# A change to a kernel

A Trainium2 kernel in Tile. Each change is traced through the code before it is run; then its result is given, and at the end why.

## The inputs

From the reference program:

~~~python
D_MODEL = 1024
BATCH = 1
SEQ = 1024
DEPTH = 2
DEC_BATCH = 8
DEC_SEQ = 1
PAST_LEN = 8192
PAGE_SIZE = 128
N_CONV_LAYERS = (DEPTH + 1) // 2
N_SSM_LAYERS = DEPTH // 2
CONV_WIDTH = 31
EXPAND = 2
D_INNER = EXPAND * D_MODEL
HEAD_DIM_SSM = 64
N_HEADS_SSM = D_INNER // HEAD_DIM_SSM
N_GROUPS_SSM = 8
HEADS_PER_GROUP = N_HEADS_SSM // N_GROUPS_SSM
D_STATE = 128
SSM_CONV_WIDTH = 4
SSM_CONV_DIM = D_INNER + 2 * N_GROUPS_SSM * D_STATE
SSM_IN_DIM = D_INNER + SSM_CONV_DIM + N_HEADS_SSM
CHUNK = 128
D_FF = ((8 * D_MODEL // 3 + 255) // 256) * 256
PLE_DIM = 256
EPS = 1e-6
kernel_name = "hybrid_conformer_mamba2_decode_step"
~~~

The reference program's inputs, by name, type and shape:

~~~text
x_prompt: float32 [1, 1024, 1024]
x_sample: float32 [8, 1, 1024]
p_prompt: float32 [2, 1, 1024, 256]
p_sample: float32 [2, 8, 1, 256]
state_conv_mixer: float32 [1, 8, 30, 1024]
state_ssm: float32 [1, 8, 32, 64, 128]
state_ssm_conv: float32 [1, 8, 3, 4096]
g_mix: float32 [2, 1024]
g_ffn: float32 [2, 1024]
g_ple: float32 [2, 1024]
g_final: float32 [1024]
cv_w_pw1: float32 [1, 1024, 2048]
cv_b_pw1: float32 [1, 2048]
cv_w_dw: float32 [1, 31, 1024]
cv_b_dw: float32 [1, 1024]
cv_ln_g: float32 [1, 1024]
cv_ln_b: float32 [1, 1024]
cv_w_pw2: float32 [1, 1024, 1024]
cv_b_pw2: float32 [1, 1024]
ssm_w_in: float32 [1, 1024, 6176]
ssm_w_conv: float32 [1, 4, 4096]
ssm_b_conv: float32 [1, 4096]
ssm_dt_bias: float32 [1, 32]
ssm_a_log: float32 [1, 32]
ssm_d: float32 [1, 32]
ssm_norm_g: float32 [1, 2048]
ssm_w_out: float32 [1, 2048, 1024]
ffn_w_gate: float32 [2, 1024, 2816]
ffn_w_up: float32 [2, 1024, 2816]
ffn_w_down: float32 [2, 2816, 1024]
ple_w_proj: float32 [2, 256, 1024]
ple_w_gate: float32 [2, 1024, 1024]
~~~

## The kernel

This version passes the check below. Parts that the changes do not touch are left out, as marked.

~~~python
from contextlib import ExitStack
from itertools import chain
import concourse.bass as bass
import concourse.tile as tile
from concourse import mybir
from concourse._compat import with_exitstack
F32 = mybir.dt.float32
F32R = mybir.dt.float32r
AF = mybir.ActivationFunctionType
ALU = mybir.AluOpType
AX = mybir.AxisListType
PSUM = bass.MemoryType.PSUM
DRAM = bass.MemoryType.DRAM
P = 128
D = 1024
KT = D // P
SEQ = 1024
NS = 8
T = SEQ + NS
DFF = 2816
CW = 31
NH = 32
# ... lines 23 to 28 stand in the diff
NF = DFF // P
FF_CHUNKS = (4, 4, 4, 4, 3, 3)
EPS = 1e-6
TAPPED = ()
SCALED_LATER = (0, 1, 2)
FILL = (2, 4, 4)
BANDS = (1, 2, 3)
WEB = 6
LOWG = ()
BANDED = tuple(m for m in range(KT) if m not in TAPPED)
VEC = {}
def _vec(name, n):
    VEC[name] = (sum(v[1] for v in VEC.values()), n)
for _name, _n in (("g_mix", 16), ("g_ffn", 16), ("g_ple", 16), ("g_final", 8), ("b_pw1", 16),
                  ("b_dw", 8), ("ln_g", 8), ("ln_b", 8), ("b_pw2", 8),
# ... lines 44 to 47 left out
def trunk_kernel(ctx: ExitStack, tc: tile.TileContext, I, O):
    nc = tc.nc
    V, S, G, TE = nc.vector, nc.scalar, nc.gpsimd, nc.tensor
    const = ctx.enter_context(tc.tile_pool(name="const", bufs=1))
    wp = ctx.enter_context(tc.tile_pool(name="wp", bufs=2))
    up = ctx.enter_context(tc.tile_pool(name="up", bufs=1, side="right"))
    dram = ctx.enter_context(tc.tile_pool(name="scr", bufs=1, space=DRAM))
    proj_d = [dram.tile([KT, P, T], F32, name=f"proj{i}") for i in range(2)]
    h_d = [dram.tile([KT, P, T], F32, name=f"h_d{i}") for i in range(2)]
    hid_d = [[dram.tile([P, T], F32, name=f"hid{i}_{f}") for f in range(NF)] for i in range(2)]
    r_d = dram.tile([KT, P, T], F32, name="r_d")
    y_d = [dram.tile([P, SEQ], F32, name=f"y_d{k}") for k in range(16)]
    ac_d = dram.tile([256 * P], F32, name="ac_d")
    bc_d = [dram.tile([NS * 256], F32, name=f"bc_d{g}") for g in range(NG)]
    vec = const.tile([P, NVEC], F32, name="vec")
    ident = const.tile([P, P], F32, name="ident")
    umask = const.tile([P, P], F32, name="umask")
    far = const.tile([P, P], F32, name="far")
    lraw = const.tile([P, P], F32, name="lraw")
    ones = const.tile([P, P], F32, name="ones")
    mean = const.tile([P, P], F32, name="mean")
    eps = const.tile([P, 1], F32, name="eps")
    V.memset(ones, 1.0)
    V.memset(mean, 1.0 / D)
# ... lines 72 to 77 stand in the diff
        nc.sync.dma_start(out=ident, in_=I["ident"])
        nc.sync.dma_start(out=umask, in_=I["umask"])
        nc.sync.dma_start(out=lraw, in_=I["lmask"])
        S.activation(out=far, in_=lraw, func=AF.Copy, scale=1e30)
    def col(name, i, n=1):
        o = VEC[name][0] + i
        return vec[:, o:o + n]
    def phases(t):
        v = t.rearrange("p (o c) -> p o c", c=PH)
        return v[:, :, :P], v[:, :, P]
    def as32(t):
        return t.bitcast(F32)
    def split(raw, hi, lo, scale=None, eng=V):
        if scale is None:
            S.activation(out=hi, in_=raw, func=AF.Copy)
            eng.tensor_tensor(out=lo, in0=raw, in1=as32(hi), op=ALU.subtract)
        else:
            S.activation(out=hi, in_=raw, func=AF.Copy, scale=scale)
            V.scalar_tensor_tensor(out=lo, in0=raw, scalar=scale, in1=as32(hi), op0=ALU.mult, op1=ALU.subtract)
    def slab(src, n, extra=None, bufs=2):
        raw = wp.tile([P, 1024], F32, name="wraw", tag="wraw")
        if extra is None:
            hi = wp.tile([P, 1024], F32R, name="whi", tag="whi")
            lo = wp.tile([P, 1024], F32R, name="wlo", tag="wlo")
        else:
            hi = extra.tile([P, 1024], F32R, name="xhi", tag="xhi", bufs=bufs)
            lo = extra.tile([P, 1024], F32R, name="xlo", tag="xlo", bufs=bufs)
        nc.sync.dma_start(out=raw[:, :n], in_=src)
        split(raw[:, :n], hi[:, :n], lo[:, :n])
        return hi[:, :n], lo[:, :n]
# ... lines 108 to 111 left out
    def product(out, w, m, xs, o, n):
        wh, wl = w
        k = len(xs)
        for i, (xh, xl) in enumerate(xs):
            mm3(out, wh[:, i, m:m + P], wl[:, i, m:m + P], xh[:, o:o + n], xl[:, o:o + n], i == 0, i == k - 1)
    def kview(w, k):
        return tuple(a.rearrange("p (k m) -> p k m", k=k) for a in w)
    queue = []
    def later(k, fn):
        queue.append([k, fn])
# ... lines 122 to 129 left out
    def behind(ins, *others):
        for x in others:
            tc.add_manual_dep(ins.ins, x.ins.name,
                              mybir.DependencyInfo(mybir.DependencyClass.NoSync, mybir.DependencyReason.DATA))
        return ins
    npool = []
    stats = []
    def open_norms(pool):
        npool[:] = [pool]
        stats[:] = [pool.tile([P, T], F32, name=f"stat{i}") for i in range(3)]
    class Norm:
        def __init__(self, ps):
            self.ps = ps
            self.acc = stats[0]
            stats[1], stats[2] = stats[2], stats[1]
            self.rstd = stats[1]
            self.seen = set()
            self.tail = None
        def add(self, x, o, n, eng=G, square=None):
            if square is not None:
                if o not in self.seen:
                    self.seen.add(o)
                    return square.tensor_tensor(out=self.acc[:, o:o + n], in0=x, in1=x, op=ALU.mult)
                sq = npool[0].tile([P, 384], F32, name="sq", tag="sq", bufs=2)
                square.tensor_tensor(out=sq[:, :n], in0=x, in1=x, op=ALU.mult)
            elif o not in self.seen:
                self.seen.add(o)
                return S.activation(out=self.acc[:, o:o + n], in_=x, func=AF.Square)
            else:
                sq = npool[0].tile([P, 384], F32, name="sq", tag="sq", bufs=2)
                self.squared = S.activation(out=sq[:, :n], in_=x, func=AF.Square)
            return eng.tensor_tensor(out=self.acc[:, o:o + n], in0=self.acc[:, o:o + n], in1=sq[:, :n], op=ALU.add)
        def add_last(self, x, n):
            sq = npool[0].tile([P, 384], F32, name="sq", tag="sq", bufs=2)
            S.activation(out=sq[:, :n], in_=x, func=AF.Square)
            self.tail = sq[:, :n]
        def finish(self, o, n):
            st = self.ps.tile([P, 512], F32, name="st", tag="st", bufs=1)
            TE.matmul(st[:, :n], lhsT=mean, rhs=self.acc[:, o:o + n], start=True, stop=self.tail is None)
            if self.tail is not None:
                TE.matmul(st[:, :n], lhsT=mean, rhs=self.tail, start=False, stop=True)
                self.tail = None
            r = self.rstd[:, o:o + n]
            root = S.activation(out=r, in_=st[:, :n], func=AF.Sqrt, bias=eps)
            return root, V.reciprocal(out=r, in_=r)
    def utile(k, dtype=F32R):
        return up.tile([P, T], dtype, name="u", tag="ua" if k < 4 else "ub", bufs=KT)
    U = [(utile(k), utile(k)) for k in range(KT)]
    def scaled_split(x, g, rstd, u, o, n, eng=V):
        uh, ul = u
        t = npool[0].tile([P, 384], F32, name="un", tag="un", bufs=2)
        V.scalar_tensor_tensor(out=t[:, :n], in0=x[:, o:o + n], scalar=g, in1=rstd[:, o:o + n],
                               op0=ALU.mult, op1=ALU.mult)
        split(t[:, :n], uh[:, o:o + n], ul[:, o:o + n], eng=eng)
    def ple_load(i, pt, stage, blocks=BLK, ks=(0, 1)):
        for o, n in blocks:
            for k in ks:
                raw = stage(k, o, n)
                nc.sync.dma_start(out=raw, in_=I["p"][i, k, :, o:o + n])
                split(raw, pt[k][0][:, o:o + n], pt[k][1][:, o:o + n])
    def ple_products(pool, ps, i, pt, tag, halves=(0, 1), w=None):
        for s in halves:
            w = w or kview(slab(I["w_proj"][i, s], 1024), 2)
            for mm in range(4):
                m = 4 * s + mm
                stg = pool.tile([P, T], F32, name="pstg", tag=tag, bufs=3 if tag == "v" else 2)
                for o, n in BLK:
                    a = ps.tile([P, 512], F32, name="a", tag="mm")
                    product(a[:, :n], w, mm * P, pt, o, n)
                    S.activation(out=stg[:, o:o + n], in_=a[:, :n], func=AF.Copy)
                nc.scalar.dma_start(out=proj_d[i][m], in_=stg)
                yield
            w = None
    OPS = ("B11", "B21", "T2", "T1", "T3", "T4", "B22")
    class Entry:
        def __init__(self, i, ps, xe):
            self.i, self.ps, self.xe = i, ps, xe
            self.rest = ExitStack()
            self.np = self.rest.enter_context(tc.tile_pool(name=f"fn{i}", bufs=1, side="right", reuse_waits="tile"))
            hb = self.rest.enter_context(tc.tile_pool(name=f"fb{i}", bufs=1, side="right", reuse_waits="tile"))
            self.tp = self.rest.enter_context(tc.tile_pool(name=f"ft{i}", bufs=1, side="right", reuse_waits="tile"))
            self.first = ExitStack()
            ha = self.first.enter_context(tc.tile_pool(name=f"fa{i}", bufs=1, side="right", reuse_waits="tile"))
            self.h = [[p.tile([P, HT], F32, name=f"h{x}{m}") for m in range(KT)] for x, p in (("b", hb), ("a", ha))][::-1]
            self.rstd = [None, None]
            self.acc = [None, None]
            self.X = [{}, {}]
        def add(self, j, m, b):
            i = self.i
            o = QT * b
            x = self.h[j][m][:, o:o + QT]
# ... lines 221 to 234 stand in the diff
                TE.matmul(st[:, :QT], lhsT=mean, rhs=self.acc[j][:, o:o + QT], start=True, stop=True)
                r = self.rstd[j][:, o:o + QT]
                S.activation(out=r, in_=st[:, :QT], func=AF.Sqrt, bias=eps)
                V.reciprocal(out=r, in_=r)
        def slot(self, j, op, x):
            if j == 0 and op != "T4":
                return self.xe.tile([P, T], F32R, name=f"x{op}{x}", tag="xe", bufs=12)
            if j == 0:
                tag = "ua"
            else:
                tag = "ua" if op in ("B11", "B21", "T2") else "ub"
            return up.tile([P, T], F32R, name=f"x{op}{x}", tag=tag, bufs=KT)
        def prepare(self, j):
            i, h, r = self.i, self.h[j], self.rstd[j]
            def scaled(name, k0):
                t = self.tp.tile([P, 4, HT], F32, name=name)
                for k in range(4):
                    V.scalar_tensor_tensor(out=t[:, k], in0=h[k0 + k], scalar=col("g_ffn", 8 * i + k0 + k), in1=r,
                                           op0=ALU.mult, op1=ALU.mult)
                return t[:, :, :QT], t[:, :, QT:]
            def operand(op, src):
                hi, lo = (self.slot(j, op, x).rearrange("p (k t) -> p k t", k=4) for x in "hl")
                split(src, hi, lo)
                self.X[j][op] = hi, lo
            b11, b12 = scaled("b1", 0)
            operand("B11", b11)
            b21, b22 = scaled("b2", 4)
            operand("B21", b21)
            V.tensor_tensor(out=b11, in0=b12, in1=b11, op=ALU.subtract)
            t2 = self.tp.tile([P, 4, QT], F32, name="t2")
            V.tensor_tensor(out=t2, in0=b22, in1=b11, op=ALU.subtract)
            operand("T2", t2)
            operand("T1", b11)
            V.tensor_tensor(out=b12, in0=b22, in1=b12, op=ALU.subtract)
            operand("T3", b12)
            V.tensor_tensor(out=b21, in0=b21, in1=t2, op=ALU.subtract)
            operand("T4", b21)
            operand("B22", b22)
    STEPS7 = (("A", "A11", "B11"), ("B", "A12", "B21"), ("A", "S2", "T2"), ("C", "S1", "T1"),
              ("A", "S3", "T3"), ("A", "A22", "T4"), ("C", "S4", "B22"))
    def gate_up(i, entry, ps):
        with ExitStack() as stack:
            def sub(name):
                return stack.enter_context(tc.tile_pool(name=f"{name}{i}", bufs=1, reuse_waits="tile"))
            def weights(f, pool):
                rg = wp.tile([P, 1024], F32, name="wraw", tag="wraw")
                ru = wp.tile([P, 1024], F32, name="wraw", tag="wraw")
                nc.sync.dma_start(out=rg, in_=I["w_gate"][i, f])
                nc.sync.dma_start(out=ru, in_=I["w_up"][i, f])
                W = {}
                def put(names, src, p, tag):
                    n = 512 * len(names)
                    hi, lo = (p.tile([P, n], F32R, name=f"{tag}{x}", tag=f"{tag}{x}") for x in "hl")
                    split(src, hi, lo)
                    for q, name in enumerate(names):
                        W[name] = tuple(t[:, 512 * q:512 * q + 512].rearrange("p (k m) -> p k m", k=4) for t in (hi, lo))
                hi, lo = wp.tile([P, 1024], F32R, name="whi", tag="whi"), wp.tile([P, 1024], F32R, name="wlo", tag="wlo")
                split(rg, hi, lo)
                for q, name in enumerate(("A11", "A12")):
                    W[name] = tuple(t[:, 512 * q:512 * q + 512].rearrange("p (k m) -> p k m", k=4) for t in (hi, lo))
# ... lines 295 to 298 left out
                V.tensor_tensor(out=s2, in0=s1, in1=rg[:, :512], op=ALU.subtract)
                put(("S2", "S1"), sa, pool, "wa")
                V.tensor_tensor(out=s3, in0=rg[:, :512], in1=ru[:, :512], op=ALU.subtract)
                V.tensor_tensor(out=s4, in0=rg[:, 512:], in1=s2, op=ALU.subtract)
# ... lines 303 to 305 left out
            def units(us):
                state = [dict() for _ in us]
                for bank_, a, x in STEPS7:
                    for (f, j, W), d in zip(us, state):
                        if bank_ not in d:
                            d[bank_] = ps.tile([P, 512], F32, name=f"p{bank_}", tag="mm")[:, :QT]
# ... lines 312 to 316 left out
                        xh, xl = entry.X[j][x]
# ... lines 318 to 321 left out
            def evict(f, j, d, a):
                pool = small[j % len(small)]
                def e(name):
                    return pool.tile([P, QT], F32, name=name)
# ... lines 326 to 328 left out
                elif a == "A12":
                    s = d["s1"] = e("s1")
                    V.tensor_tensor(out=s, in0=d["B"], in1=d["p1"], op=ALU.add)
                    S.activation(out=s, in_=s, func=AF.Silu)
# ... lines 333 to 339 left out
                elif a == "A22":
                    d["hid"] = pool.tile([P, HT], F32, name="hid")
                    V.tensor_tensor(out=d["hid"][:, :QT], in0=d["A"], in1=d["s1"], op=ALU.mult)
                elif a == "S4":
                    s = d["u2"]
                    V.tensor_tensor(out=s, in0=d["C"], in1=s, op=ALU.add)
                    S.activation(out=s, in_=s, func=AF.Silu)
                    V.tensor_tensor(out=d["hid"][:, QT:], in0=s, in1=d["u3"], op=ALU.mult)
                    nc.sync.dma_start(out=hid_d[i][f][:, HT * j:HT * j + HT], in_=d["hid"])
# ... lines 349 to 351 left out
            entry.finish(1)
            entry.prepare(1)
            units([(0, 0, W)])
            units([(0, 1, W)])
            entry.rest.close()
            pools.append(sub("gb"))
            small.append(sub("gf"))
# ... lines 359 to 361 left out
    def ffn(i, entry, ps, xs):
        gate_up(i, entry, ps)
        xs.close()
        hs = ExitStack()
        open_norms(hs.enter_context(tc.tile_pool(name=f"np{i}f", bufs=1, side="right", reuse_waits="tile")))
        hpool = hs.enter_context(tc.tile_pool(name=f"hp{i}f", bufs=1, side="right", reuse_waits="tile"))
        h = [hpool.tile([P, T], F32, name=f"h{m}") for m in range(KT)]
        with tc.tile_pool(name=f"ffn{i}", bufs=2, reuse_waits="tile") as pool:
            starts = [sum(FF_CHUNKS[:c]) for c in range(len(FF_CHUNKS))]
            last = len(FF_CHUNKS) - 1
            def hidden(c):
                out = []
                for f in range(starts[c], starts[c] + FF_CHUNKS[c]):
                    raw = pool.tile([P, T], F32, name="hraw", tag="hraw")
                    nc.sync.dma_start(out=raw, in_=hid_d[i][f])
                    hl = [pool.tile([P, T], F32R, name="hh", tag="hh", bufs=6) if c == last else
                          up.tile([P, T], F32R, name="hh", tag="ub" if c % 2 else "ua", bufs=KT) for _ in "hl"]
                    split(raw, *hl)
                    out.append(tuple(hl))
                return out
            def down(c, s, extra=None):
                k = FF_CHUNKS[c]
                o0 = starts[c] * P * D + s * P * k * 256
                src = I["w_down"][i, o0:o0 + P * k * 256].rearrange("(p x) -> p x", p=P)
                return kview(slab(src, k * 256, extra), k)
            def add_down(w, mm, m, hid, o, n):
                a = ps.tile([P, 512], F32, name="a", tag="mm")
                product(a[:, :n], w, mm * P, hid, o, n)
# ... lines 390 to 392 left out
            for m in range(KT):
                nc.sync.dma_start(out=h[m], in_=h_d[i][m])
            for c in range(last):
                for s in range(4):
                    w = down(c, s)
                    for mm in range(2):
                        for o, n in BLK:
                            add_down(w, mm, 2 * s + mm, hid, o, n)
# ... lines 401 to 404 left out
            with tc.tile_pool(name=f"ffx{i}", bufs=2, reuse_waits="tile") as xp:
                norm = Norm(ps)
                ws = []
                for o, n in BLK:
                    for m in range(KT):
                        if o == 0 and m % 2 == 0:
                            ws.append(down(last, m // 2, xp if m >= 4 else None))
                        add_down(ws[m // 2], m % 2, m, hid, o, n)
                        norm.add(h[m][:, o:o + n], o, n)
                        split(h[m][:, o:o + n], u[m][0][:, o:o + n], u[m][1][:, o:o + n],
                              scale=col("g_ple", 8 * i + m))
                    later(4, lambda o=o, n=n: norm.finish(o, n))
        return h, hs, u, norm.rstd
    def grouped(xp, weight, emit, after, cut=4):
        for ms in (range(cut), range(cut, KT)):
            ws = {}
            for o, n in BLK:
                for m in ms:
                    if o == 0:
                        ws[m] = kview(slab(weight(m), 1024, xp if m - ms[0] >= 2 else None, len(ms) - 2), KT)
                    emit(m, ws[m], o, n)
# ... lines 426 to 428 left out
    def ple(i, h, nu, rstd2, ps, after):
        with tc.tile_pool(name=f"pleg{i}", bufs=2, reuse_waits="tile") as pool:
            norm = Norm(ps)
            def emit(m, w, o, n):
                pj = pool.tile([P, 384], F32, name="pj", tag="pj", bufs=3)
                nc.sync.dma_start(out=pj[:, :n], in_=proj_d[i][m, :, o:o + n])
                a = ps.tile([P, 512], F32, name="a", tag="mm")
                product(a[:, :n], w, 0, nu, o, n)
# ... lines 437 to 441 left out
                if o != BLK[-1][0] or m < KT - 1:
                    norm.add(h[m][:, o:o + n], o, n, V)
                else:
                    behind(S.activation(out=warm[:, :1], in_=warm[:, 1:], func=AF.Sqrt), x, norm.squared)
                    norm.add_last(h[m][:, o:o + n], n)
            def done(o, n):
                def run():
                    norm.finish(o, n)
                    after(norm.rstd, o, n)
                later(1, run)
            grouped(pool, lambda m: I["w_pgate"][i, m], emit, done, 2)
    l1a = None
    ps0 = ExitStack()
    ps = ps0.enter_context(tc.tile_pool(name="ps0", bufs=7, space=PSUM, reuse_waits="tile"))
    hp = ExitStack()
    open_norms(hp.enter_context(tc.tile_pool(name="np0", bufs=1, side="right", reuse_waits="tile")))
    hpool = hp.enter_context(tc.tile_pool(name="hp0", bufs=1, side="right", reuse_waits="tile"))
    h = [hpool.tile([P, T], F32, name=f"h{m}") for m in range(KT)]
    with tc.tile_pool(name="l0", bufs=2, reuse_waits="tile") as pool:
        norm = Norm(ps)
        def load_x(o, n):
            for m in range(KT):
                nc.sync.dma_start(out=h[m][:, o:o + n], in_=I["x"][m, :, o:o + n])
# ... lines 465 to 467 left out
        def ready(b):
            o, n = BLK[b]
            for m in range(KT):
                if b in SCALED_LATER:
                    split(h[m][:, o:o + n], U[m][0][:, o:o + n], U[m][1][:, o:o + n], scale=col("g_mix", m))
                else:
                    scaled_split(h[m], col("g_mix", m), norm.rstd, U[m], o, n)
        def pw1_weights(m):
            return [kview(slab(I["w_pw1"][i], 1024), KT) for i in (m, m + KT)]
        with tc.tile_pool(name="ple0", bufs=2, reuse_waits="tile") as pp:
            pt = [(pp.tile([P, T], F32R, name="ph", tag="ph"), pp.tile([P, T], F32R, name="pl", tag="pl"))
                  for _ in range(2)]
            praw = [pp.tile([P, T], F32, name="praw", tag="praw") for _ in range(2)]
            w0 = [wp.tile([P, 1024], F32, name="wraw", tag="wraw")] + \
                [pp.tile([P, 1024], F32R, name=f"w{x}", bufs=1) for x in "hl"]
            for k in range(2):
                hf = slice(512 * k, 512 * k + 512)
                nc.sync.dma_start(out=w0[0][:, hf], in_=I["w_proj"][0, 0, :, hf])
                split(*(t[:, hf] for t in w0))
                ple_load(0, pt, lambda k, o, n: praw[k][:, o:o + n], BLK[:1], (k,))
            ple_load(0, pt, lambda k, o, n: praw[k][:, o:o + n], BLK[1:])
            nc.sync.dma_start(out=vec, in_=I["vec"])
            load_x(*BLK[0])
            w1 = pw1_weights(0)
            for b in BLK[1:]:
                load_x(*b)
            for _ in ple_products(pp, ps, 0, pt, "pstg", (0,), kview(w0[1:], 2)):
                pass
            squares(*BLK[0])
            if 0 not in SCALED_LATER:
                norm.finish(*BLK[0])
            ready(0)
        cs = pool.tile([P, T], F32, name="cs", tag="cs", bufs=1)
# ... lines 501 to 504 left out
        with tc.tile_pool(name="conv", bufs=2, reuse_waits="tile") as cp:
            def pw1(m, out, w=None):
                wa, wg = w or pw1_weights(m)
                v = cp.tile([P, T], F32, name="v", tag="v", bufs=3)
                out.append(v)
                for i, (o, n) in enumerate(BLK):
                    a = ps.tile([P, 512], F32, name="a", tag="mm")
                    product(a[:, :n], wa, 0, U, o, n)
                    b = ps.tile([P, 512], F32, name="b", tag="mm")
                    product(b[:, :n], wg, 0, U, o, n)
                    if i in SCALED_LATER:
                        r = norm.rstd[:, o:o + n]
# ... lines 517 to 523 left out
                    S.activation(out=g[:, :n], in_=s[:, :n], func=AF.Sigmoid, bias=col("b_pw1", KT + m))
                    V.scalar_tensor_tensor(out=v[:, o:o + n], in0=t[:, :n], scalar=col("b_pw1", m), in1=g[:, :n],
                                           op0=ALU.add, op1=ALU.mult)
                    yield
                S.activation(out=st[:, m, :, CW - 1], in_=phases(v)[1], func=AF.Copy)
            def conv(m, v):
                vo = phases(v)[0]
                V.tensor_copy(out=vlast[:, m].rearrange("p (b o) -> p o b", o=8), in_=vo[:, :, P - 4:P])
                c = h[m]
                cv, c8 = phases(c)
                taps(m, vo, cv)
                if m not in TAPPED:
                    bands(m, c)
                pr = cp.tile([P, NS, CW], F32, name="pr", tag="pr", bufs=1)
                wv = col("w_dw", CW * m, CW).unsqueeze(1).broadcast_to([P, NS, CW])
                V.tensor_tensor(out=pr, in0=st[:, m], in1=wv, op=ALU.mult)
                V.tensor_reduce(out=c8, in_=pr, axis=AX.X, op=ALU.add)
                V.tensor_scalar(out=c8, in0=c8, scalar1=col("b_dw", m), scalar2=None, op0=ALU.add)
# ... lines 542 to 548 stand in the diff
            def taps(m, vo, cv):
                S.activation(out=cv, in_=vo, func=AF.Identity, scale=col("w_dw", CW * m + CW - 1), bias=col("b_dw", m))
                for d in range(1, CW):
                    e, f = divmod(d, 8)
                    w = col("w_dw", CW * m + CW - 1 - d)
                    parts = []
                    if e not in BANDS or m in TAPPED:
                        parts.append((cv[:, f:, e:], vo[:, :8 - f, :P - e]))
                    if f and (e + 1 not in BANDS or m in TAPPED):
                        parts.append((cv[:, :f, e + 1:], vo[:, 8 - f:, :P - e - 1]))
                    for dst, src in parts:
                        V.scalar_tensor_tensor(out=dst, in0=src, scalar=w, in1=dst, op0=ALU.mult, op1=ALU.add)
            def load_raw(m, v):
                vo = phases(v)[0]
                raw = cp.tile([P, 8, P + 4], F32, name="craw", tag="craw")
                G.memset(raw[:, :, 0:4], 0.0)
                craw[m] = raw, [nc.sync.dma_start(out=raw[:, g, 4:], in_=vo[16 * g:16 * g + 16]) for g in range(8)]
            craw = {}
            def bands(m, c):
                raw = craw[m][0]
                nb = len(BANDS)
                hb = cp.tile([P, 64 * nb], F32, name="hb", tag="hb")
                nc.sync.dma_start(out=hb, in_=I["w_band"][m])
                back = cp.tile([P, 8, P], F32, name="back", tag="back")
                for q in range(2):
                    acc = ps.tile([P, 4, P], F32, name="cacc", tag="mm")
                    for j in range(4):
                        g = 4 * q + j
                        we = cp.tile([P, nb, P], F32, name="we", tag="we", bufs=WEB)
                        hv = hb[:, 8 * nb * g:8 * nb * (g + 1)].rearrange("p (e o) -> p e o", e=nb)
                        V.tensor_tensor(out=we.rearrange("p e (c o) -> p e c o", o=8), in0=cm,
                                        in1=hv.unsqueeze(2).broadcast_to([P, nb, 16, 8]), op=ALU.mult)
                        for i, e in enumerate(BANDS):
                            TE.matmul(acc[:, j], lhsT=we[:, i], rhs=raw[:, g, 4 - e:132 - e],
                                      start=i == 0, stop=i == nb - 1)
                    co = cp.tile([P, 4, P], F32, name="co", tag="co")
                    S.activation(out=co, in_=acc, func=AF.Copy)
                    for j in range(4):
                        g = 4 * q + j
                        x = nc.sync.dma_start(out=back[16 * g:16 * g + 16], in_=co[:, j])
# ... lines 589 to 594 stand in the diff
                norm.finish(*BLK[0])
            for b in (1, 2):
                squares(*BLK[b])
                if b in SCALED_LATER:
                    ready(b)
                    next(it)
                    norm.finish(*BLK[b])
                else:
                    next(it)
                    norm.finish(*BLK[b])
                    ready(b)
            nc.sync.dma_start(out=st, in_=I["conv_state"])
            nc.sync.dma_start(out=cmask, in_=I["cmask"])
            for _ in it:
                pass
            load_consts()
            load_raw(0, vs[0])
            for m in range(KT):
                if m + 1 < KT:
                    for _ in pw1(m + 1, vs):
                        pass
                    load_raw(m + 1, vs[m + 1])
                if m == KT - 1:
                    for i in (1, 0):
# ... lines 619 to 704 stand in the diff
        for m in range(KT):
            scaled_split(h[m], col("g_mix", 8 + m), rstd, U[m], o, n, LO[BLK.index((o, n))][m])
            nc.sync.dma_start(out=r_d[m, :, o:o + n], in_=h[m][:, o:o + n])
    l1 = ExitStack()
    pa = l1.enter_context(tc.tile_pool(name="l1a", bufs=1, reuse_waits="tile"))
    def new_raw():
        raw = pa.tile([P, 3 + T], F32, name="raw", tag="raw", bufs=2)
        G.memset(raw[:, 0:3], 0.0)
        return raw
    raws = [new_raw(), new_raw()]
    cst = pa.tile([P, 32, NS, 4], F32, name="cst")
    ncp = pa.tile([P, 32, 3], F32, name="ncp")
    xs_all = pa.tile([P, 32, NS], F32, name="xs_all")
    zs_all = pa.tile([P, 16, NS], F32, name="zs_all")
# ... lines 719 to 722 left out
    nc.sync.dma_start(out=cst, in_=I["ssm_conv_state"])
    nc.sync.dma_start(out=rows, in_=I["rows"])
    def bank(tag, bufs=1):
        return ps.tile([P, 512], F32, name=tag, tag=tag, bufs=bufs)
# ... lines 727 to 741 left out
    def in_proj(w, dst, sample, func, off=0):
        for o, n in BLKP:
            a = bank("mm", mm_bufs[0])
            product(a[:, :n], w, 0, U, o, n)
            by_token(dst[:, off:off + T], a, o, n, func)
            if o == BLKP[-1][0]:
                G.tensor_copy(out=sample, in_=dst[:, off + SEQ:off + T])
            tick()
            yield
    def win(i):
        return kview(slab(I["w_in"][i], 1024), KT)
    ple(0, h, U, rstd, ps, after0)
    its = [in_proj(win(16 + ct), raw, cst[:, ct, :, 3], AF.Copy, 3) for ct, raw in zip((16, 24), raws)]
    for it in its:
        for _ in range(2):
            next(it)
    flush()
    for it in its:
        for _ in it:
            pass
    ps0.close()
    hp.close()
    with tc.tile_pool(name="ps1", bufs=1, space=PSUM, reuse_waits="tile") as ps, \
            tc.tile_pool(name="l1b", bufs=2, reuse_waits="tile") as pool:
# ... lines 766 to 773 left out
        for tag, shape, n in (("bf", [512], 3), ("cf", [512], 3), ("btok", [512], 3), ("ztok", [4, 256], 4),
# ... lines 775 to 777 left out
                              ("zf", [T], 1)):
            pool.tile([P] + shape, F32, name="order", tag=tag, bufs=n)
        def decays():
# ... lines 781 to 785 left out
            ab, e, w1, ln, a_t = v9(t1, 0), v9(t1, 1), v9(t1, 2), v9(t2, 0), v9(t2, 1)
# ... lines 787 to 790 left out
            nc.sync.dma_start(out=wr, in_=I["w_dt"])
            nc.sync.dma_start(out=e2, in_=I["e2"])
            nc.sync.dma_start(out=t3[:NH, P:2 * P], in_=I["m32"])
            split(wr, wh, wl)
            dT = pool.tile([P, T], F32, name="dTt", tag="zf", bufs=1)
            for o, n in BLKP:
                pdt = bank("mm", 3)
                for k in range(KT):
                    wk = slice(k * NH, (k + 1) * NH)
                    mm3(pdt[:NH, :n], wh[:, wk], wl[:, wk], U[k][0][:, o:o + n], U[k][1][:, o:o + n],
# ... lines 801 to 812 left out
            S.activation(out=e, in_=ab, func=AF.Exp, scale=-1.0)
            V.tensor_scalar(out=w1, in0=e, scalar1=1.0, scalar2=None, op0=ALU.add)
            S.activation(out=ln, in_=w1, func=AF.Ln)
            V.tensor_scalar(out=ab, in0=w1, scalar1=-1.0, scalar2=None, op0=ALU.add)
            V.tensor_tensor(out=e, in0=e, in1=ab, op=ALU.subtract)
            V.reciprocal(out=w1, in_=w1)
            V.tensor_tensor(out=e, in0=e, in1=w1, op=ALU.mult)
            V.tensor_tensor(out=ln, in0=ln, in1=e, op=ALU.add)
            V.scalar_tensor_tensor(out=dt, in0=dt, scalar=0.0, in1=ln, op0=ALU.max, op1=ALU.add)
# ... lines 822 to 825 left out
            for lhs, dst in ((umask, ea), (lraw, dtd), (ones, cd)):
# ... lines 827 to 829 left out
                if dst is ea:
                    S.activation(out=nac.rearrange("p c h -> p (c h)"), in_=b[:, :256], func=AF.Copy, scale=-1.0)
# ... lines 832 to 851 left out
        def xbc_tile(ct, w, raw=None):
            if raw is None:
                raw = new_raw()
                for _ in in_proj(w, raw, cst[:, ct, :, 3], AF.Copy, 3):
                    pass
            G.tensor_copy(out=ncp[:, ct], in_=raw[:, SEQ:SEQ + 3])
            tag = "xf" if ct < 16 else ("bf" if ct < 24 else "cf")
            out = []
            for hf in range(2):
                d = pool.tile([P, 512], F32, name=tag, tag=tag, bufs=2 if ct < 16 else 3)
                o = 512 * hf
                S.activation(out=d, in_=raw[:, 3 + o:515 + o], func=AF.Identity, scale=col("w_conv", 4 * ct + 3),
                             bias=col("b_conv", ct))
                for j in (2, 1, 0):
                    V.scalar_tensor_tensor(out=d, in0=raw[:, j + o:j + o + 512], scalar=col("w_conv", 4 * ct + j),
                                           in1=d, op0=ALU.mult, op1=ALU.add)
                S.activation(out=d, in_=d, func=AF.Silu)
                out.append(d)
            pr = pool.tile([P, NS, 4], F32, name="spr", tag="spr")
            V.tensor_tensor(out=pr, in0=cst[:, ct],
                            in1=col("w_conv", 4 * ct, 4).unsqueeze(1).broadcast_to([P, NS, 4]), op=ALU.mult)
            s8 = pool.tile([P, NS], F32, name="s8", tag="s8")
            V.tensor_reduce(out=s8, in_=pr, axis=AX.X, op=ALU.add)
            S.activation(out=xs_all[:, ct], in_=s8, func=AF.Silu, bias=col("b_conv", ct))
            return out
        def z_tile(zt, w):
            z = pool.tile([P, T], F32, name="zf", tag="zf", bufs=1)
            for _ in in_proj(w, z, zs_all[:, zt], AF.Silu):
# ... lines 880 to 889 left out
        grp = [dict() for _ in range(NG)]
        def xbc_group(g):
            d = grp[g]
            def b_():
                d["bf"] = bf = xbc_tile(16 + g, *(weights() if g else (None, raws[0])))
                d["btok"] = []
                for hf in range(2):
                    t = pool.tile([P, 4, P], F32, name="btok", tag="btok", bufs=3)
                    later(2, lambda hf=hf, t=t: to_tokens(bf[hf], t, 0))
                    d["btok"].append(t)
# ... lines 900 to 1027 left out
        def sample_norm(g0, g1):
# ... lines 1029 to 1037 left out
            def finish():
                b = bank("cb")
                TE.matmul(b[:, :8 * n], lhsT=ones, rhs=t2.rearrange("p a b -> p (a b)"), start=True, stop=True)
                S.activation(out=r, in_=b[:, :8 * n].rearrange("p (a b) -> p a b", a=n), func=AF.Copy)
                r2 = r.rearrange("p (a i) b -> p a i b", i=2)
                q = t2[:, :n // 2]
                V.tensor_tensor(out=q, in0=r2[:, :, 0], in1=r2[:, :, 1], op=ALU.add)
                S.activation(out=q, in_=q, func=AF.Sqrt, bias=eps, scale=1.0 / 256)
                V.reciprocal(out=q, in_=q)
                V.tensor_tensor(out=t.rearrange("p (a i) b -> p a i b", i=2),
                                in0=t.rearrange("p (a i) b -> p a i b", i=2),
                                in1=q.unsqueeze(2).broadcast_to([P, n // 2, 2, NS]), op=ALU.mult)
                V.tensor_tensor(out=ysm[:, sl], in0=t, in1=hb(col("norm_g", 2 * g0, n), n, NS), op=ALU.mult)
# ... lines 1051 to 1128 left out
    with tc.tile_pool(name="ps2", bufs=7, space=PSUM, reuse_waits="tile") as ps:
        mm_bufs[0] = 7
        xs = ExitStack()
        xe = xs.enter_context(tc.tile_pool(name="xe1", bufs=1, side="right", reuse_waits="tile"))
        C = [tuple(xe.tile([P, T], F32R, name="c", tag="xe", bufs=12) for _ in "hl") for k in range(4)]
        for _ in w_out(2, load_y(2, C, staging, ysm)):
            pass
        ys = load_y(3, U[:4], staging, ysm)
        entry = Entry(1, ps, xe)
# ... lines 1138 to 1154 left out
        h, hp, u, rstd = ffn(1, entry, ps, xs)
        out = ctx.enter_context(tc.tile_pool(name="out", bufs=1)).tile([P, KT, BLK[-1][1]], F32, name="out")
        def after1(rstd, o, n):
            for m in range(KT):
                hx, g, r = h[m][:, o:o + n], col("g_final", m), rstd[:, o:o + n]
# ... lines 1160 to 1213 left out
    a["w_pw2"] = mtiles(f["cv_w_pw2"][0])
# ... lines 1215 to 1253 left out
def kernel(**inputs):
# ... lines 1255 to 1260 left out
    arrays, I, O = {}, {}, {}
    for name, a in _layout(inputs).items():
        arrays[f"in_{name}"] = a
        I[name] = nc.dram_tensor(f"in_{name}", a.shape, _mybir.dt.from_np(a.dtype), kind="ExternalInput").ap()
    for name, shape in _OUT_SHAPES.items():
        O[name] = nc.dram_tensor(f"out_{name}", shape, _mybir.dt.from_np(np.dtype("float32")), kind="ExternalOutput").ap()
# ... lines 1267 to 1281 left out
~~~

## The check

Each version is built for the chip and then run in the instruction-level simulator with its race detector on. The run must end, and the outputs must be finite and agree with the reference within bounds. A version can fail by a data race, a semaphore race, a deadlock, NaN or inf, wrong values, a read of memory that it has not written, or a refusal by the build. The simulator fills memory that was never written with NaN and refuses most reads of bytes that still belong to an earlier tile. Tile gives a tile its slot at its first write; tiles of one tag take their slots in the order in which the code first writes them, while other ready work may be reordered; a deadlock over slots is found when the kernel is built.

## Change 1, to the kernel above

~~~diff
--- before.py
+++ after.py
@@ -23,6 +23,7 @@
 NG = 8
 PH = SEQ // 8 + 1
 BLK = ((0, 344), (344, 344), (688, 344))
+BLQ = tuple((T // 4 * b, T // 4) for b in range(4))
 BLKP = ((0, 388), (388, 386), (774, 258))
 HT = T // 2
 QT = T // 4
@@ -72,6 +73,7 @@
     V.memset(eps, EPS)
     warm = const.tile([P, 2], F32, name="warm")
     V.memset(warm, 1.0)
+    acc0 = const.tile([P, HT], F32, name="acc0")
     half = const.tile([P, 4], F32, name="half")
     V.memset(half, -0.5)
     def load_consts():
@@ -221,14 +223,17 @@
             nc.sync.dma_start(out=h_d[i][m, :, HT * j + o:HT * j + o + QT], in_=x)
             if self.acc[j] is None:
                 self.acc[j] = self.np.tile([P, HT], F32, name="acc", tag="acc")
-                self.rstd[j] = self.np.tile([P, HT], F32, name="rstd", tag="rstd", bufs=2)
+            self.square(self.acc[j][:, o:o + QT], x, m, self.np)
+        @staticmethod
+        def square(acc, x, m, pool):
             if m == 0:
-                S.activation(out=self.acc[j][:, o:o + QT], in_=x, func=AF.Square)
+                S.activation(out=acc, in_=x, func=AF.Square)
                 return
-            sq = self.np.tile([P, QT], F32, name="sq", tag="sq", bufs=2)
+            sq = pool.tile([P, QT], F32, name="sq", tag="sq", bufs=2)
             S.activation(out=sq, in_=x, func=AF.Square)
-            G.tensor_tensor(out=self.acc[j][:, o:o + QT], in0=self.acc[j][:, o:o + QT], in1=sq, op=ALU.add)
+            G.tensor_tensor(out=acc, in0=acc, in1=sq, op=ALU.add)
         def finish(self, j):
+            self.rstd[j] = self.np.tile([P, HT], F32, name="rstd", tag="rstd", bufs=2)
             for b in range(2):
                 o = QT * b
                 st = self.ps.tile([P, 512], F32, name="st", tag="st", bufs=1)
@@ -542,7 +547,7 @@
                 if m == 0:
                     S.activation(out=cs, in_=c, func=AF.Copy)
                 elif m == KT - 1:
-                    for o, n in BLK:
+                    for o, n in BLQ:
                         V.tensor_tensor(out=cs[:, o:o + n], in0=cs[:, o:o + n], in1=c[:, o:o + n], op=ALU.add)
                 else:
                     V.tensor_tensor(out=cs, in0=cs, in1=c, op=ALU.add)
@@ -589,6 +594,11 @@
                         if m == KT - 2 and q == 1:
                             behind(x, *craw[KT - 1][1])
                 V.tensor_tensor(out=phases(c)[0], in0=phases(c)[0], in1=back, op=ALU.add)
+            class Lent:
+                pool = cp
+                def tile(self, *args, **kw):
+                    return self.pool.tile(*args, **kw)
+            lent = Lent()
             vs = []
             it = pw1(0, vs, w1)
             if 0 in SCALED_LATER:
@@ -619,86 +629,94 @@
                         praw = [utile(0, F32) for _ in range(2)]
                         ple_load(i, U[4 + 2 * i:6 + 2 * i], lambda k, o, n: praw[k][:, o:o + n])
                     U[:4] = [(utile(0), utile(0)) for _ in range(4)]
-                    it = chain(ple_products(cp, ps, 1, U[6:], "v"), ple_products(cp, ps, 0, U[4:6], "v", (1,)))
+                    it = chain(ple_products(lent, ps, 1, U[6:], "v"), ple_products(lent, ps, 0, U[4:6], "v", (1,)))
                     for _ in range(FILL[0]):
                         next(it)
                 conv(m, vs[m])
             nc.sync.dma_start(out=O["conv_p"], in_=vlast)
             nc.sync.dma_start(out=O["conv_s"], in_=st)
+        with tc.tile_pool(name="lnw", bufs=1, reuse_waits="tile") as lp:
+            lent.pool = lp
             ln = Norm(ps)
             for _ in range(FILL[1]):
                 next(it)
-            mus = []
-            for o, n in BLK:
+            def center(b):
+                o, n = BLQ[b]
                 mu = ps.tile([P, 512], F32, name="mu", tag="mm")
                 TE.matmul(mu[:, :n], lhsT=mean, rhs=cs[:, o:o + n], start=True, stop=True)
-                mus.append(mu)
-            def center(b, m):
-                o, n = BLK[b]
-                cx = h[m][:, o:o + n]
-                return V.tensor_tensor(out=cx, in0=cx, in1=mus[b][:, :n], op=ALU.subtract)
-            def square(b, m):
-                o, n = BLK[b]
-                return ln.add(h[m][:, o:o + n], o, n, V if b == 0 else G, None if b == 0 else G)
-            def finish(b, root_behind=(), recip_behind=()):
-                root, recip = ln.finish(*BLK[b])
-                behind(root, *root_behind)
-                behind(recip, *recip_behind)
+                for m in range(KT):
+                    cx = h[m][:, o:o + n]
+                    V.tensor_tensor(out=cx, in0=cx, in1=mu[:, :n], op=ALU.subtract)
+                    ln.add(cx, o, n, G)
+            def finish(b):
+                root, recip = ln.finish(*BLQ[b])
                 behind(S.activation(out=warm[:, :1], in_=warm[:, 1:], func=AF.Silu), root)
-                return root, recip
-            def apply(b, m):
-                o, n = BLK[b]
-                t = npool[0].tile([P, 384], F32, name="un", tag="un", bufs=2)
-                x = V.tensor_tensor(out=t[:, :n], in0=h[m][:, o:o + n], in1=ln.rstd[:, o:o + n], op=ALU.mult)
-                s = pool.tile([P, 384], F32, name="s", tag="s")
-                y = S.activation(out=s[:, :n], in_=t[:, :n], func=AF.Silu, bias=col("ln_b", m), scale=col("ln_g", m))
-                V.tensor_copy(out=U[m][0][:, o:o + n], in_=s[:, :n])
-                z = V.tensor_tensor(out=U[m][1][:, o:o + n], in0=s[:, :n], in1=as32(U[m][0][:, o:o + n]), op=ALU.subtract)
-                return x, y, z
-            for m in range(KT):
-                center(0, m)
-                x = square(0, m)
-            for m in range(4):
-                behind(center(1, m), x)
-                square(1, m)
-            for _ in range(FILL[2]):
+            def apply(b):
+                o, n = BLQ[b]
+                for m in range(KT):
+                    t = lp.tile([P, QT], F32, name="lt", tag="lt", bufs=4)
+                    V.tensor_tensor(out=t, in0=h[m][:, o:o + n], in1=ln.rstd[:, o:o + n], op=ALU.mult)
+                    S.activation(out=t, in_=t, func=AF.Silu, bias=col("ln_b", m), scale=col("ln_g", m))
+                    split(t, U[m][0][:, o:o + n], U[m][1][:, o:o + n])
+            def pw2_first(m, w, b):
+                o, n = BLQ[b]
+                x = lp.tile([P, QT], F32, name="rx", tag="rx", bufs=4)
+                nc.sync.dma_start(out=x, in_=I["x"][m, :, o:o + n])
+                a = ps.tile([P, 512], F32, name="a", tag="mm")
+                product(a[:, :n], w, 0, U, o, n)
+                V.scalar_tensor_tensor(out=x, in0=a[:, :n], scalar=col("b_pw2", m), in1=x, op0=ALU.add, op1=ALU.add)
+                nc.sync.dma_start(out=h_d[0][m, :, o:o + n], in_=x)
+                Entry.square(acc0[:, o:o + n], x, m, lp)
+            def pw2_weights(m, extra):
+                return kview(slab(I["w_pw2"][m], 1024, lp if extra else None, 4), KT)
+            center(0)
+            for _ in range(2):
                 next(it)
-            root, recip = finish(0)
+            center(1)
+            finish(0)
             for _ in it:
                 pass
-            for m in range(KT):
-                x, y, z = apply(0, m)
-            for m in range(4, KT):
-                behind(center(1, m), recip)
-                square(1, m)
-            for m in range(KT):
-                behind(center(2, m), x)
-                square(2, m)
-            for b in (1, 2):
-                finish(b, (y,), (z,))
-                for m in range(KT):
-                    x, y, z = apply(b, m)
+            ws = [pw2_weights(m, False) for m in range(2)]
+            apply(0)
+            for m in range(6):
+                if m >= 2:
+                    ws.append(pw2_weights(m, True))
+                pw2_first(m, ws[m], 0)
+            finish(1)
+            apply(1)
+            center(2)
+            for m in range(6):
+                pw2_first(m, ws[m], 1)
+            finish(2)
+            center(3)
+            apply(2)
+            finish(3)
+            for m in (6, 7):
+                w = pw2_weights(m, False)
+                for b in range(2):
+                    pw2_first(m, w, b)
+            apply(3)
     hp.close()
     xs = ExitStack()
     entry = Entry(0, ps, xs.enter_context(tc.tile_pool(name="xe0", bufs=1, reuse_waits="tile")))
-    for j in range(2):
+    entry.acc[0] = acc0
+    for m in range(KT):
+        nc.sync.dma_start(out=entry.h[0][m], in_=h_d[0][m, :, :HT])
+    for m in range(KT):
+        nc.sync.dma_start(out=entry.h[1][m], in_=I["x"][m, :, HT:])
+    for m in range(KT):
+        w = kview(slab(I["w_pw2"][m], 1024), KT)
         for b in range(2):
-            for m in range(KT):
-                o = QT * b
-                nc.sync.dma_start(out=entry.h[j][m][:, o:o + QT], in_=I["x"][m, :, HT * j + o:HT * j + o + QT])
-        for m in range(KT):
-            w = kview(slab(I["w_pw2"][m], 1024), KT)
-            for b in range(2):
-                o = QT * b
-                a = ps.tile([P, 512], F32, name="a", tag="mm")
-                product(a[:, :QT], w, 0, U, HT * j + o, QT)
-                hx = entry.h[j][m][:, o:o + QT]
-                V.scalar_tensor_tensor(out=hx, in0=a[:, :QT], scalar=col("b_pw2", m), in1=hx, op0=ALU.add, op1=ALU.add)
-                entry.add(j, m, b)
-            if j == 1 and m == 1:
-                entry.finish(0)
-                entry.prepare(0)
-                entry.first.close()
+            o = QT * b
+            a = ps.tile([P, 512], F32, name="a", tag="mm")
+            product(a[:, :QT], w, 0, U, HT + o, QT)
+            hx = entry.h[1][m][:, o:o + QT]
+            V.scalar_tensor_tensor(out=hx, in0=a[:, :QT], scalar=col("b_pw2", m), in1=hx, op0=ALU.add, op1=ALU.add)
+            entry.add(1, m, b)
+        if m == 1:
+            entry.finish(0)
+            entry.prepare(0)
+            entry.first.close()
     h, hp, U, rstd = ffn(0, entry, ps, xs)
     LO = ((V, G) * 4,) * 3
     def after0(rstd, o, n):
~~~

### Trace

1. The diff, hunk by hunk.
   - `BLQ` adds four blocks of 258 columns over T = 1032.
   - `acc0`, a [128, 516] fp32 tile, joins `const`.
   - `Entry.square` becomes a static helper, and `rstd` is now created in `finish`.
   - The last add into `cs` goes over `BLQ`.
   - `Lent` forwards `tile` to `cp`, later to `lp`.
   - The layer norm leaves `conv` for a new pool `lnw` (tags `v`, `lt`, `rx`, `sq`, `xhi`, `xlo`). It computes pw2 of the first half there and stores to `h_d[0]`.
   - The entry code reloads half 0 from `h_d[0]` and computes only half 1.

2. `BLQ` gives (0,258), (258,258), (516,258), (774,258), so the last block ends at 1032. HT = 516 and QT = 258, so blocks 0 and 1 are exactly half 0. A 258-column fp32 output takes 1032 bytes of a 2048-byte bank. The three-block norm width is gone from every caller of `ln`; its `seen` set gets 0, 258, 516 and 774, each new at m = 0. The first trip writes `acc` by Square, and m = 1..7 add on GpSimd from SBUF. Temporaries of 384 columns hold 258.

3. Does `Lent` leave a generator with a tile of a closed pool? `ple_products` creates `stg`, fills it in three blocks, issues `nc.scalar.dma_start(out=proj_d[i][m], in_=stg)` and only then yields. At the yield no later line uses that `stg`. The next trip calls `lent.tile` and gets one from `lp` with `bufs=3`. The class body `pool = cp` sees the enclosing variable, and `lent.pool = lp` sets the instance, so resolution works. The DMA out of the last `cp` tile is an accessor that the release of `cp` waits for.

4. Trip counts of `it`: 8 products for layer 1 and 4 for layer 0, 12 in all. `FILL[0]` takes 2, `FILL[1]` 4, the new loop 2, and `for _ in it` the last 4. No `next` meets an exhausted generator. The drain comes before `apply(0)`, so the reads of `U[4:8]` as PLE operands stand before the overwriting `split` into `U[m]`, and Tile orders the write after them.

5. Weight slots. `wp` has two slots each for `whi` and `wlo`. After the drain, m = 0 and 1 take both. m = 2..5 take `xhi` and `xlo` in `lp`, four slots each, one per weight. `pw2_first(1, ws[1], 1)` is the last reader of the `wp` pair and precedes the slabs for m = 6 and 7. Could the `wraw` slots block? Each raw slab is released after its own split, which depends on nothing later. No wait cycle appears.

6. PSUM: `ps0` has `mm` in 7 banks and `st` in 1, 8 in all. `center` holds one `mu` until eight subtractions end, instead of three as before. `finish` writes `st`, and the Sqrt reads it before the next block gets it. The matmul groups of `center`, `finish` and `pw2_first` sit alone in their banks, with `start=True` on their first product.

7. `apply`: `t` is multiplied on VectorE, Silu runs in place on ScalarE, and `split` writes hi as F32R and lo by subtraction. This computes what the removed chain computed. Block b of all eight `U[m]` is written before `pw2_first(., ., b)` reads it, for b = 0 and 1. Blocks 2 and 3 are written by `apply(2)` and `apply(3)`, before the half-1 products at `HT + o`, o = 0 and 258.

8. `pw2_first`: `rx` is loaded with x, gets a + bias + x, and is stored to `h_d[0][m, :, o:o+258]`. Square reads it too. Four `rx` slots rotate; the fifth waits for the store and the Square of the first, which are earlier work. `acc0` at o = 0 is written by m = 0, added to for m = 1..5, then by 6 and 7; o = 258 likewise. All 16 (m, block) pairs occur once.

9. Who writes `entry.h[0][m]`? `nc.sync.dma_start(out=entry.h[0][m], in_=h_d[0][m, :, :HT])` reads both stored blocks. Does the sync queue alone order store and load? The Trainium skill says two DMAs on one queue are not ordered and the completion semaphore must be waited on. `h_d` is a DRAM tile of a pool, so Tile sees the write-then-read and emits that wait. `entry.add(1, m, b)` stores columns 516..1031, so the later `h[m]` load sees all 1032.

10. `entry.acc[0] = acc0` makes `finish(0)` read the const tile. `acc[1]` is allocated from `np` at its first add. `rstd` now comes from `finish(0)` and `finish(1)` in that order, in two slots, before `prepare` reads each. `finish(0)` at m == 1 follows all of half 0. `first.close()` follows `prepare(0)`, the last reader of `h[0]`.

11. Space. `lp` holds, with slots padded to 32 bytes, 3·4128 + 2·1056 + 4·1056 + 4·1056 + 8·4096 = 12384 + 2112 + 4224 + 4224 + 32768 = 55712 bytes. Beside it stand `up` 66048, `hp0` 33024, `np0` 12384 + 3072 = 15456, and `wp` 24576. With `cs` at 4128 that is 198944, against the skill's about 208 KiB, which takes off a 16 KiB DMA scratch. The six const squares take 3072 and `acc0` 2080, and `vec`, small tiles and the rest of `l0` come on top. The declarations of `vec`'s full width and of the tiles at lines 501 to 504 are left out, so the total cannot be closed. The conv phase also takes in `acc0`, while `np0` loses its `un` tiles, and its total is equally unprintable. This remains an open risk of refusal.

12. New operands: GpSimd touches only SBUF (`acc0`, `sq`). VectorE takes at most one PSUM input (`mu`, `a`). DMAs touch SBUF and DRAM only. Nothing illegal appears.

13. Weighing: the riskiest new access is half 0's trip through `h_d[0]`, closed by Tile's tracking of the DRAM tile. The values agree and no slot cycle was found. The single open point is the space beside `lp` and in `conv`, resting on lines left out. The forecast is a pass, with a build refusal for space as the main alternative.

Verdict before the run: it passes the check (chance of passing: 66 in 100).

### Result

The version passed the check. It also gave the right result on a Trainium2 chip.

## Why change 1 passed

A near version deadlocked:

~~~text
DeadlockException: Deadlock detected!
Tile rx_3312 (needed by I-3313, InstDMACopy from kernel.py::664) is waiting for a slot of tag 'rx' (without tag= or offset=, a tile's tag is its name) of pool 'lnw' (bufs=4); all of that tag's slots are held by rx_3168, rx_3198, rx_3236, rx_3274.
Tile whi_3019 (needed by I-3022, InstActivation from kernel.py::94) is waiting for a slot of tag 'whi' (without tag= or offset=, a tile's tag is its name) of pool 'wp' (bufs=2); all of that tag's slots are held by whi_2970, whi_2976.
[cut]
~~~

From that version to this one:

~~~diff
--- before.py
+++ after.py
@@ -673,9 +673,9 @@
             for _ in range(2):
                 next(it)
-            ws = [pw2_weights(m, False) for m in range(2)]
             center(1)
             finish(0)
             for _ in it:
                 pass
+            ws = [pw2_weights(m, False) for m in range(2)]
             apply(0)
             for m in range(6):
~~~

The easiest place to break was the order of `for _ in it: pass` and `ws = [pw2_weights(m, False) for m in range(2)]`. Of the 12 trips of `it`, 2 + 4 + 2 = 8 come before the drain. They finish layer 1, so the drain's first trip calls `slab(I["w_proj"][i, s], 1024)` for layer 0, which takes one of two `whi` slots in `wp`. Here that slab comes before `ws`.

In the near version `ws` came first. Its two tiles, likely whi_2970 and whi_2976, held both slots until `pw2_first(m, ws[m], 1)`, and whi_3019, likely the layer 0 slab, waited. The four remaining PLE products read `U[4:6]`, which the `split` in `apply(0)` overwrites. So `apply(0)` waits for those products, and every `pw2_first` contracts over all eight `U[m]`. The four `rx` tiles are then never released, which is the message's wait of rx_3312.

The rule comes from the code and the message: a holder that waits on work needing its own slot closes a cycle. The build found it, so no program reached a chip. The changed version also gave the right result on a chip.

The trace in hindsight. Steps 4 and 5 decided it: step 4 gave "The drain comes before `apply(0)`" and the reads of `U[4:8]`, and step 5 that after the drain `m` = 0 and 1 take both `wp` slots. Neither said that the last four trips open with a `w_proj` slab needing `whi`, so the slot cycle that the order prevents was not named. Step 11's sum rested on left-out declarations; the build's acceptance settles the space doubt. The run also settles the reload of `h_d[0]` in step 9.

To carry over. When weight loads move near a generator that is drained later, check whether its remaining trips still need a slot of the same tag, and whether the holders' release waits on those trips through overwritten operands.
